# A change to a kernel

A Trainium2 kernel in raw Bass. Each change is traced through the code before it is run; then its result is given, and at the end why.

## The inputs

From the reference program:

~~~python
D_MODEL = 1024
BATCH = 1
SEQ = 256
DEPTH = 2
N_MIXERS = 2
N_MLA_LAYERS = (DEPTH + 1) // 2
N_SB_LAYERS = DEPTH // 2
BLOCK_Q = 128
EPS = 1e-6
MLA_HEADS = 8
MLA_Q_LORA = 384
MLA_KV_LORA = 256
MLA_NOPE = 128
MLA_ROPE = 64
MLA_V = 128
ROPE_THETA = 10000.0
POS_OFFSET_MAX = 4096
SB_HEADS = 8
SB_HEAD_DIM = D_MODEL // SB_HEADS
MEM_LEN = 256
MEM_HEADS = 4
MEM_HEAD_DIM = 128
D_FF = 4 * D_MODEL
NEG_BIG = -1e30
N_A_LAYERS = DEPTH // 2
N_B_LAYERS = DEPTH - N_A_LAYERS
ALPHA = (2.0 * DEPTH) ** 0.25
BETA = (8.0 * DEPTH) ** -0.25
LN_EPS = 1e-5
NEG_INF = -1e30
RET_HEADS = 4
RET_QK_DIM = D_MODEL // RET_HEADS
RET_V_DIM = 2 * D_MODEL // RET_HEADS
RET_CHUNK = 128
RET_IN = 2 * RET_HEADS * RET_QK_DIM + 2 * RET_HEADS * RET_V_DIM
NSA_HEADS = 16
NSA_GROUPS = 4
NSA_REP = NSA_HEADS // NSA_GROUPS
NSA_HEAD_DIM = D_MODEL // NSA_HEADS
N_BRANCH = 3
CMP_STRIDE = 16
CMP_LEN = 2 * CMP_STRIDE
CMP_HIDDEN = 256
SLC_BLOCK = 64
SLC_TOPK = 16
WINDOW = 512
Q_BLOCK = 128
def setup_inputs(seed=0):
    out = dict(first_inputs(seed))
    for name, value in second_inputs(seed + 1).items():
        if name != "x":
            out[name + "_2"] = value
    return out
def setup_inputs(seed=0):
    import zlib
    import numpy as np
    out = dict(_drawn_inputs(seed))
    spreads = {}
    factors = {'norm_mix': 3.725,
     'norm_cross': 8.0,
     'norm_mem': 7.554,
     'mla_g_q': 8.0,
     'mla_g_kv': 5.909,
     'ada_b_2': 3.32,
     'kv_ada_b_2': 29.213,
     'cmp_pe_2': 8.0,
     'cmp_b1_2': 62.566}
    for name, (base, spread) in spreads.items():
        noise = np.random.default_rng([zlib.crc32(name.encode()), seed]).standard_normal(out[name].shape)
        drawn = base * np.exp(spread * noise) if base else spread * noise
        out[name] = jnp.asarray(drawn.astype(out[name].dtype))
    for name, factor in factors.items():
        out[name] = (out[name] * factor).astype(out[name].dtype)
    return out
~~~

## The kernel

This version passes the check below. Parts that the changes do not touch are left out, as marked.

~~~python
import concourse.bass as bass
import numpy as np
from concourse import mybir
from contextlib import ExitStack
F32 = mybir.dt.float32
F32R = mybir.dt.float32r
I32 = mybir.dt.int32
U32 = mybir.dt.uint32
ALU = mybir.AluOpType
ACT = mybir.ActivationFunctionType
AX_X = mybir.AxisListType.X
P = 128
D = 1024
C = D // P
T = 256
TB = T // P
# ... lines 17 to 20 left out
MLA_H, Q_LORA, KV_LORA, NOPE, ROPE = 8, 384, 256, 128, 64
QC, KVC = Q_LORA // P, KV_LORA // P
SB_H, XA_H, HD = 8, 4, 128
# ... lines 24 to 28 left out
HC = PEER_H * 2
# ... lines 30 to 40 left out
HOT = 4
# ... lines 42 to 44 left out
BANKS = 4
# ... lines 46 to 49 left out
    for name, count in (("setup", 0), ("mla", 24), ("cross0", 6), ("mlp0", 16), ("sb", 8),
                        ("cross1", 6), ("mlp1", 16), ("retention", 16), ("groups", 12), ("route0", 18),
                        ("weigh0", T // 4), ("shared", 11), ("nsa", 9), ("route1", 18), ("weigh1", T // 4)):
# ... lines 53 to 55 left out
UNITS = first_units()
MODS = DEPTH * 48 + 16
def first_rows():
    start, n = {}, 0
    for name, count in (("mla", 4), ("cross0", 2), ("mlp0", FF), ("sb_values", C), ("sb", C), ("cross1", 2), ("mlp1", FF),
                        ("values", 2 * C), ("retention", 2 * C), ("experts0", P), ("compression", 4), ("nsa", 4), ("experts1", P)):
# ... lines 62 to 111 left out
    def up(self, k=1):
        self.n += k
        return self.n
def build(nc, I, out):
    with ExitStack() as ctx:
        def sb(name, shape, dt=F32):
            return ctx.enter_context(nc.sbuf_tensor(name, shape, dt))
        def sem(name):
            return ctx.enter_context(nc.semaphore(name))
        hT = sb("hT", [P, C, T])
        with ExitStack() as first_life:
            ring = first_life.enter_context(nc.sbuf_tensor("ring", [P, RING, PANEL], F32))
            xn = first_life.enter_context(nc.sbuf_tensor("xn", [P, C, T], F32))
# ... lines 125 to 128 left out
        x_high = sb("x_high", [P, C, T], F32R)
        x_low = sb("x_low", [P, C, T], F32R)
# ... lines 131 to 135 left out
        vecs = sb("vecs", [P, 3 * P])
        peT = sb("peT", [P, 2, CMP_LEN])
        mods = sb("mods", [P, MODS + 3 * C])
        shifts = mods[:, MODS:]
        cmp_w2 = sb("cmp_w2", [P, 2, 2, NSA_D])
        cmp_w2k = sb("cmp_w2k", [P, 2, 2, NSA_D])
        route = sb("route", [P, TB, 3, P])
# ... lines 143 to 147 left out
        std, rstd = spread[:, 0:2 * T], spread[:, 2 * T:4 * T]
# ... lines 149 to 161 left out
        V_MIX, V_CROSS, V_MEM, V_MLP, V_FINAL = 0, 16, 32, 48, 64
        V_GQ, V_GKV = 72, 75
        V_LNG, V_LNB, V_KVB, V_C = P, P + 32, P + 64, P + 80
        V_ADAB = 2 * P
        M_KV = 96
# ... lines 167 to 214 left out
        whole_x = sq[:, 0:C, :]
# ... lines 216 to 240 left out
        pqT = mem(HC, T)
        keysT = mem(HC, N_KEYS)
        score = [mem(HC, N_KEYS) for _ in range(TB)]
# ... lines 244 to 266 left out
        dve_step = sem("dve_step")
        act_step = sem("act_step")
        stats_done = sem("stats_done")
        mean_done = sem("mean_done")
        std_ready = sem("std_ready")
        centered = sem("centered")
# ... lines 273 to 278 stand in the diff
        ret_loaded = sem("ret_loaded")
        c_ready = sem("c_ready")
        trig_asked = sem("trig_asked")
        trig_ready = sem("trig_ready")
# ... lines 283 to 303 left out
        x_split = sem("x_split")
# ... lines 305 to 343 left out
        BANK_ORDER = (3, 0, 1, 2)
        def turned(b):
# ... lines 346 to 357 left out
        def _(sp):
# ... lines 359 to 362 left out
            def panels(count, issue, free):
                n0 = issued.n
                issued.up(count)
                looped = count >= 2 * RING and count % RING == 0
# ... lines 367 to 392 left out
            split, tile_freed = Count(), [None] * RING
# ... lines 394 to 429 left out
            sp.dma_start(hT[:, :, :], I["x"]).then_inc(x_loaded, 16)
            sp.dma_start(keep[:, :], I["keep_const"]).then_inc(const_loaded, 16)
            sp.dma_start(vecs[:, :], I["vectors"]).then_inc(vecs_loaded, 16)
# ... lines 433 to 483 left out
            def peer(l):
                column_tiles(I["peer_w_q_2"][l], 8)
                sp.wait_ge(unit_done, units.n - 7)
                sp.dma_start(keysT, I["peer_keys_2"][l]).then_inc(keys_loaded, 16)
                units.up(8)
                row_tiles(I["peer_u_2"][l], P)
                row_tiles(I["peer_v_2"][l], P)
                bare.up(P)
                units.up(2 + T // 4)
                panels_next()
# ... lines 494 to 547 left out
            for half in range(2):
                sp.wait_ge(out_ready, half + 1)
                sp.dma_start(out[:, 4 * half:4 * half + 4, :], hT[:, 4 * half:4 * half + 4, :]).then_inc(stored, 16)
            sp.wait_ge(stored, 32)
        @block.gpsimd
        def _(pool):
# ... lines 554 to 566 left out
        def _(pe):
            units, operands, loads = Count(), Count(), [0] * RING
            panels = Count()
            items, outs, hidden = Count(), Count(), Count()
            split, lifts, halved, earlies, cuts = Count(), Count(), Count(), Count(), Count()
# ... lines 572 to 585 left out
            def wait_operand():
                pe.wait_ge(operand_ready, operands.up())
# ... lines 588 to 637 left out
            def out_rows(count, src, dmas=1):
# ... lines 639 to 647 left out
                if count >= 2 * RING:
                    s0 = panels.n
# ... lines 650 to 656 left out
                    panels.up(count)
# ... lines 658 to 660 left out
            def column_products(dst, a, high, low, chunk_ready=None):
                pe.wait_ge(*high)
                for c in range(C):
                    if chunk_ready:
                        pe.wait_ge(*chunk_ready(c))
                    cols = w_high[:, a, c * P:(c + 1) * P]
                    nc.tensor.matmul(dst, cols, x_high[:, c, :], start=c == 0, stop=False)
                    nc.tensor.matmul(dst, cols, x_low[:, c, :], start=False, stop=False)
                pe.wait_ge(*low)
# ... lines 670 to 676 stand in the diff
                        q, a = k // 2, k % 2
# ... lines 678 to 691 stand in the diff
                units.up(count)
            def late_squares(to=7):
                for b in range(C // 2):
                    pe.wait_ge(h_squared, earlies.n * (C // 2) + b + 1)
# ... lines 696 to 698 left out
            def value_rows(first_bank, chunk_ready=None, beside=None):
                for k in range(C):
                    pe.wait_ge(high_ready, split.n + k + 1)
                    if chunk_ready:
                        pe.wait_ge(*chunk_ready(k))
                    for i, (x, w) in enumerate(((x_high, w_high), (x_low, w_high), (x_high, w_low))):
                        if i == 2:
                            pe.wait_ge(low_ready, split.n + k + 1)
# ... lines 707 to 712 left out
                    if beside:
                        beside(k)
                split.up(C)
            def split_token_rows(count):
                n0, m0, r0 = split.n, halved.n, cuts.n
                def tiles(j, opening=False):
                    for k in range(RING):
                        for half in range(2):
# ... lines 721 to 724 left out
                            for i, (x, w) in enumerate(((x_high, w_high), (x_low, w_high), (x_high, w_low))):
# ... lines 726 to 753 left out
            def attend(n, group, scores, turn, weigh, freed=(exp_done, 0)):
# ... lines 755 to 760 left out
                for i in range(n + 2):
                    if i + 1 < n:
                        begin(i + 1)
                    if 1 <= i <= n:
                        b = items.n + i - 1
                        pe.wait_ge(probs_ready, b + 1)
                        turn(i - 1, prob[:, b % 3, :], turned(b)).then_inc(probs_turned, 1)
# ... lines 768 to 892 left out
            def mla_weigh(p, *pT):
                for e in range(2):
                    cols = slice((2 * p + e) * HD, (2 * p + e + 1) * HD)
# ... lines 896 to 968 left out
            for g in range(2):
                for p in range(2):
# ... lines 971 to 973 left out
                    for e in range(2):
                        k = 2 * p + e
                        cols = slice((4 * g + k) * HD, (4 * g + k + 1) * HD)
                        nc.tensor.matmul(ps[:, 6 + p, e * T:(e + 1) * T], VT[:, 0, cols],
                                         sb_keep[:, 2 * g + p, e * T:(e + 1) * T], start=True, stop=True, skip_group_check=True)
                        mm = nc.tensor.matmul(ps[:, 6 + p, e * T + P:(e + 1) * T], VT[:, 1, cols],
# ... lines 980 to 987 left out
            def layer_norm(order=BANK_ORDER):
                for b in order:
                    wait_operand()
                    for c in (2 * b, 2 * b + 1):
                        mm = nc.tensor.matmul(ps[:, 7, 0:T], ones, hT[:, c, :], start=c == 2 * order[0],
                                              stop=c == 2 * order[-1] + 1)
                mm.then_inc(mean_done, 1)
                for b in range(C // 2):
                    pe.wait_ge(squared, norms.n * C // 2 + b + 1)
                    for c in (2 * b, 2 * b + 1):
                        mm = nc.tensor.matmul(ps[:, 7, 0:T], ones, sq[:, c, :], start=c == 0, stop=c == C - 1)
# ... lines 999 to 1006 stand in the diff
                    for i in range(4):
                        u = open_unit()
                        for k in range(4):
                            n = 4 * i + k
                            mm = nc.tensor.matmul(bank(u)[:, k * P:(k + 1) * P], pqT[:, n, b * P:(b + 1) * P],
# ... lines 1012 to 1014 left out
                t0, n0 = l * P, split.n
                u0 = UNITS[f"weigh{l}"]
# ... lines 1017 to 1037 left out
                for b in range(TB):
                    u = open_unit()
                    for k in range(3):
                        mm = nc.tensor.transpose(bank(u)[:, k * P:(k + 1) * P], route[:, b, k, :], ident)
# ... lines 1042 to 1091 left out
            pe.wait_ge(modulated, norms.n * C)
# ... lines 1093 to 1207 left out
        def _(act):
            stats, items, steps, relus = Count(), Count(), Count(), Count()
            split, pairs, row_highs, opens, halved = Count(), Count(), Count(), Count(), Count()
# ... lines 1211 to 1216 left out
            def exponentials(n, spans):
                a0, width = items.n, spans[-1][1]
                for i in range(n + 2):
                    if i >= 2:
                        a = a0 + i - 2
                        act.wait_ge(probs_turned, a + 1)
                        A(probT[:, a % 2, 0:width], turned(a)[:, 0:width], ACT.Copy).then_inc(turned_taken, 1)
                    if i < n:
                        a = a0 + i
                        act.wait_ge(exp_asked, a + 1)
                        for b, (lo, hi) in enumerate(spans):
                            ins = A(prob[:, a % 3, lo:hi], ps[:, 4 + a % 2, lo:hi], ACT.Exp,
                                    bias=small[:, 4 * (a % 2) + b:4 * (a % 2) + b + 1],
# ... lines 1230 to 1232 left out
            def pair_exponentials(n):
                a0 = items.n
                for i in range(n + 3):
# ... lines 1236 to 1239 left out
                    if i < n:
                        act.wait_ge(exp_asked, a0 + i + 1)
                        at = 4 * (i % 2)
                        for b, (lo, hi) in enumerate(CAUSAL_SPANS):
                            ins = A(prob_all[:, i % 4, lo:hi], pair_scores(i)[:, lo:hi], ACT.Exp,
                                    bias=small[:, at + b:at + b + 1], accum_out=small[:, at + 2 + b:at + 3 + b])
                        ins.then_inc(exp_done, 1)
                items.up(n)
            def cross_and_mlp(l, u0, rows0):
# ... lines 1249 to 1252 left out
                def opened(high):
                    act.wait_ge(panel_used, ROWS[f"cross{l}"] + 2)
                    high(0, 0, False)
                    for c in range(C):
                        act.wait_ge(h_ready, 2 * l * (C // 2) + c // 2 + 1)
                        A(x_high[:, c, :], hT[:, c, :], ACT.Copy,
                          scale=vecs[:, V_MLP + 8 * l + c:V_MLP + 8 * l + c + 1]).then_inc(x_rounded, 1)
                    high(1, 0, False)
                    for b in range(C // 2):
                        pair = slice(2 * b, 2 * b + 2)
                        A(sq[:, pair, :], hT[:, pair, :], ACT.Square).then_inc(h_squared, 1)
# ... lines 1264 to 1270 left out
            def high_columns(count, u0, tail=None, opened=None, first=None):
                n0, p0 = split.n, pairs.n
                def high(k, j, begun=True):
                    act.wait_ge(tile_loaded[k % RING], j * 32 + 16 * (n0 // RING + k // RING + 1))
                    if begun or k >= 2:
                        if k % 2 == 0:
                            act.wait_ge(tile_used, j * BANKS + (p0 + k // 2))
                        else:
                            act.wait_ge(unit_done, j * BANKS + (u0 + k // 2))
                    A(w_high[:, k % 2, :], tile_ring[:, k % RING, :], ACT.Copy).then_inc(high_ready, 1)
                def body(j, begun=True, ahead=True):
                    for q in range(BANKS):
                        for k in (2 * q + 2, 2 * q + 3):
                            if k < 2 * BANKS or ahead:
                                high(k, j, begun)
                        if first and not begun and q == 0:
                            first()
                        if tail:
                            tail(q, j, begun)
                if opened:
                    opened(high)
                else:
                    high(0, 0, False)
                    high(1, 0, False)
                n_it = count // BANKS
                body(0, False)
                if n_it > 2:
                    with act.Fori(1, n_it - 1) as j:
                        body(j)
                body(n_it - 1, ahead=False)
                split.up(2 * count)
                pairs.up(count)
            def token_rows(src, count, rows0, cleared):
                n0, r0, m0 = split.n, row_highs.n, halved.n
                def chunk(k, j):
                    A(x_high[:, k % RING, :], src[:, j * RING + k, :], ACT.Copy).then_inc(row_high, 1)
# ... lines 1307 to 1352 left out
            def behind_values(count, panel):
                def opened(high):
                    for k in range(2):
                        act.wait_ge(panel_used, panel + count - 1 + k)
                        high(k, 0, False)
                split.up(count)
                return opened
            def square_pairs(event):
                for b in range(C // 2):
                    act.wait_ge(h_ready, event * (C // 2) + b + 1)
                    pair = slice(2 * b, 2 * b + 2)
                    A(sq[:, pair, :], hT[:, pair, :], ACT.Square).then_inc(h_squared, 1)
# ... lines 1365 to 1367 left out
            for c in range(C):
                act.wait_ge(h_ready, C // 2 + c // 2 + 1)
                A(x_high[:, c, :], hT[:, c, :], ACT.Copy,
                  scale=vecs[:, V_MIX + 8 + c:V_MIX + 9 + c]).then_inc(x_rounded, 1)
# ... lines 1372 to 1379 left out
            high_columns(8, UNITS["sb"], opened=behind_values(C, panel))
            s0 = steps.up(8) - 8
            for i, b in enumerate(SB_ORDER):
# ... lines 1383 to 1388 left out
                A(sb_fail[:, b, :], sb_fail[:, b, :], ACT.Exp, scale=-1.0).then_inc(act_step, 1)
            for i, b in enumerate(SB_ORDER):
                act.wait_ge(act_step, s0 + i + i // 3 + 2)
                A(sb_fail[:, b, :], sb_fail[:, b, :], ACT.Ln, bias=1.0).then_inc(sb_logged, 1)
# ... lines 1393 to 1397 left out
            cross_and_mlp(1, UNITS["mlp1"], ROWS["mlp1"])
# ... lines 1399 to 1403 left out
            for c in range(C):
                act.wait_ge(final_normed, c + 1)
                for dst in (whole_x, x_high):
                    ins = A(dst[:, c, :], hT[:, c, :], ACT.Identity, bias=mods[:, c:c + 1], scale=mods[:, 8 + c:9 + c])
                ins.then_inc(final_shaped, 1)
                if c >= 3:
                    value_high(c - 1, panel)
# ... lines 1411 to 1417 stand in the diff
                    pair = slice(2 * b, 2 * b + 2)
                    A(sq[:, pair, :], hT[:, pair, :], ACT.Square).then_inc(squared, 1)
                deviation([D], eps_ln)
                if m is None:
# ... lines 1422 to 1434 stand in the diff
                    act.wait_ge(tile_loaded[k % RING], j * 16 + 16 * (n0 // RING + k // RING + 1))
                    if begun or k >= 2:
                        act.wait_ge(act_sums, j * RING + (t0 + k - 1))
                    A(w_high[:, k % 2, :], tile_ring[:, k % RING, :], ACT.Copy).then_inc(high_ready, 1)
# ... lines 1439 to 1445 left out
                def tiles(j):
                    for k in range(RING):
                        high(k + 2, j)
                        gelu(k, j)
                def rows_of(j, g):
                    own = range(HOT - ACT_ROWS[g % 2], HOT)
                    for k in own:
                        ins = A(hot_row[g % 2][:, k, :], iota, ACT.Abs,
                                bias=minus[:, 0, bass.ds(j * (2 * HOT * RING) + (HOT * g + k), 1)])
                    ins.then_inc(row_diff, 1)
                    act.wait_ge(row_diff, j * (2 * RING) + (l * T // HOT + g + 1))
                    for k in own:
                        tok_k = bass.ds(j * (2 * HOT * RING) + (HOT * g + k), 1)
                        ins = A(hot_row[g % 2][:, k, :], hot_row[g % 2][:, k, :], ACT.Relu, bias=slots[:, 2, tok_k],
                                scale=minus[:, 1, tok_k])
                    ins.then_inc(act_row_hot, 1)
                def weigh_tiles(j, ahead=True):
                    for k in range(RING):
                        high(WEIGH_FROM + k + 2, j)
# ... lines 1465 to 1469 left out
                act.wait_ge(unit_done, UNITS[f"route{l}"] + 8)
                for k in range(2):
                    high(k, 0, begun=False)
# ... lines 1473 to 1476 left out
                A(route[:, :, 2, :], route[:, :, 2, :], ACT.Exp).then_inc(pick_exp, 1)
# ... lines 1478 to 1486 left out
                for k in range(RING):
                    if k + 2 < RING:
                        high(P - RING + k + 2, 0)
                    gelu_apart(P - RING + k, 0)
                split.up(P)
                token_rows(gates, P, ROWS[f"experts{l}"], (gate_merged, m0 + P - WEIGH_FROM))
            high_columns(16, UNITS["retention"], opened=behind_values(2 * C, panel))
            act.wait_ge(unit_taken, UNITS["groups"])
            A(gT, gT, ACT.Silu).then_inc(silu_ready, 1)
# ... lines 1496 to 1502 stand in the diff
                act.wait_ge(panel_used, ROWS["compression"] + 2 * (c + 1))
                A(hid_rows[:, c, :], ps[0:NSA_G * N_CMP, 4 + c, 0:CMP_HID], ACT.Gelu_apprx_tanh).then_inc(cmp_ready, 1)
            act.wait_ge(unit_taken, UNITS["nsa"] + 5)
            A(gate, gate, ACT.Sigmoid).then_inc(silu_ready, 1)
            act.wait_ge(pick_scored, 1)
# ... lines 1508 to 1514 stand in the diff
        def _(v):
            units, steps, means, items, outs = (Count() for _ in range(5))
            operands, silus, picks = (Count() for _ in range(3))
            stds, bare, residuals = Count(), Count(), Count()
            split, row_highs, lifts, halved = Count(), Count(), Count(), Count()
            V = nc.vector
            def settle(k=1):
                v.wait_ge(dve_step, steps.up(k))
# ... lines 1523 to 1534 left out
            def copy_pair(dst):
                return lambda i, u: V.tensor_copy(dst[:, bass.ds(i * 2, 2), :], bank2(u))
            def copy_tokens(dst):
                return lambda i, u: V.tensor_copy(dst[:, :, bass.ds(i * 256, 256)], bank2(u))
            def low_columns(count, op, done=unit_done, taken=unit_taken, looped=True, beside=None, opened=None, first=None):
                n0, u0 = split.n, units.n
                def low(k, j):
                    v.wait_ge(high_ready, j * (2 * BANKS) + (n0 + k + 1))
                    V.tensor_tensor(w_low[:, k % 2, :], tile_ring[:, k % RING, :], w_high[:, k % 2, :].bitcast(F32),
                                    ALU.subtract).then_inc(low_ready, 1)
                def body(j, ahead=True, first=None):
                    for q in range(BANKS):
                        for k in (2 * q + 2, 2 * q + 3):
                            if k < 2 * BANKS or ahead:
                                low(k, j)
                        if first and q == 0:
                            first()
                        v.wait_ge(done, j * BANKS + (u0 + q + 1))
                        op(j * BANKS + q, u0 + q if looped else u0 + j * BANKS + q).then_inc(taken, 1)
                        if beside:
                            beside(q, j)
                if opened:
                    opened(low)
                else:
                    low(0, 0)
                    low(1, 0)
                n_it = count // BANKS
                if looped:
                    if first:
                        body(0, first=first)
                    with v.Fori(1 if first else 0, n_it - 1) as j:
                        body(j)
                else:
                    for j in range(n_it - 1):
                        body(j)
                body(n_it - 1, ahead=False)
                split.up(2 * count)
                units.up(count)
            def token_rows(src, count, beside=None):
                n0, r0, m0 = split.n, row_highs.n, halved.n
                def chunk(k, j):
                    v.wait_ge(row_high, j * RING + (r0 + k + 1))
                    V.tensor_tensor(x_low[:, k % RING, :], src[:, j * RING + k, :], x_high[:, k % RING, :].bitcast(F32),
                                    ALU.subtract).then_inc(x_cut, 1)
                def low(k, cols):
                    return V.tensor_tensor(w_low[:, k % 2, cols], tile_ring[:, k, cols], w_high[:, k % 2, cols].bitcast(F32),
                                           ALU.subtract)
                def body(j, ahead=True):
                    for k in range(RING):
                        v.wait_ge(half_high, j * RING + (m0 + k + 1))
                        low(k, slice(0, 512)).then_inc(half_low, 1)
                        v.wait_ge(high_ready, j * RING + (n0 + k + 1))
                        low(k, slice(512, D)).then_inc(low_ready, 1)
# ... lines 1588 to 1598 left out
            def lift_sums(panels):
                v.wait_ge(panel_used, bare.up(panels))
# ... lines 1601 to 1616 left out
            def value_low(k):
                n = split.n + k
                v.wait_ge(high_ready, n + 1)
                V.tensor_tensor(w_low[:, k % 2, :], tile_ring[:, n % RING, :], w_high[:, k % 2, :].bitcast(F32),
                                ALU.subtract).then_inc(low_ready, 1)
            def operand(ins):
                operands.up()
                return ins.then_inc(operand_ready, 1)
# ... lines 1625 to 1627 left out
            def rms_apply(dst, src, col, chunks=C):
                v.wait_ge(std_ready, stds.up())
                V.reciprocal(rstd[:, 0:T], std[:, 0:T]).then_inc(dve_step, 1)
# ... lines 1631 to 1635 left out
            def residual(panels):
                v.wait_ge(panel_used, bare.up(panels))
# ... lines 1638 to 1665 left out
            def lift_turned(i):
                b = items.n + i
                v.wait_ge(probs_turned, b + 1)
                V.tensor_copy(probT[:, b % 2, 0:3 * P], turned(b)[:, 0:3 * P]).then_inc(turned_taken, 1)
# ... lines 1670 to 1707 left out
            V.tensor_scalar(turns, turns, wide, None, ALU.add).then_inc(dve_step, 1)
            settle()
            V.tensor_scalar(turns, turns, -wide, None, ALU.add).then_inc(dve_step, 1)
# ... lines 1711 to 1714 left out
            for part in (c1, c2, c3):
                V.scalar_tensor_tensor(pos_f, turns, -part, pos_f, ALU.mult, ALU.add).then_inc(dve_step, 1)
# ... lines 1717 to 1720 left out
            V.scalar_tensor_tensor(trig[:, 0, :], pos_f, float(np.pi / 2), over, ALU.add, ALU.add).then_inc(dve_step, 1)
# ... lines 1722 to 1736 left out
            V.reciprocal(rstd[:, :], std[:, :]).then_inc(dve_step, 1)
# ... lines 1738 to 1744 left out
            for i in range(4):
                scale = float((NOPE + ROPE) ** -0.5)
# ... lines 1747 to 1764 left out
            for i in range(5):
# ... lines 1766 to 1777 left out
                ins = V.tensor_tensor(dst, dst, pe_tmp[:, 0:T], ALU.add)
# ... lines 1779 to 1781 left out
            operand(ins)
# ... lines 1783 to 1786 left out
            def modulation(a):
                m0 = made.n
                each = a * RING
                def beside(k, j):
                    for i in range(a):
# ... lines 1792 to 1794 left out
                        V.scalar_tensor_tensor(z, z, 1.0, c_wide, ALU.mult, ALU.mult,
                                               accum_out=mods[:, bass.ds(m, 1)]).then_inc(mod_used, 1)
                return beside
            def modulations():
                v.wait_ge(mod_used, MODS)
                V.tensor_tensor(mods[:, 0:M_KV], mods[:, 0:M_KV], vecs[:, V_ADAB:V_ADAB + M_KV], ALU.add).then_inc(dve_step, 1)
                V.tensor_tensor(mods[:, M_KV:MODS], mods[:, M_KV:MODS], vecs[:, V_KVB:V_KVB + 16], ALU.add).then_inc(dve_step, 1)
                settle(2)
                for m in (8, 32, 56, 80, M_KV + 8):
                    ins = V.tensor_scalar(mods[:, m:m + 8], mods[:, m:m + 8], 1.0, None, ALU.add)
                ins.then_inc(dve_step, 1)
                settle()
                after = [(n, m, slice(n * C, (n + 1) * C)) for n, m in enumerate((24, M_KV, 48 + 24))]
                for n, m, cols in after:
                    ins = V.tensor_tensor(shifts[:, cols], vecs[:, V_LNB + 8 * n:V_LNB + 8 * n + 8], mods[:, m + 8:m + 16], ALU.mult)
# ... lines 1810 to 1816 stand in the diff
                square(hT[:, :, :])
                take(2, copy_pair(KT))
                operand(rms_apply(xn, hT, V_CROSS + 8 * l))
                take(2, copy_tokens(VT))
                take(2, scaled_pair(QT, float(HD ** -0.5)))
                softmax_heads(XA_H, FULL_SPANS)
                assert units.n == UNITS[f"mlp{l}"]
                u0 = units.n
                def opened(low):
                    v.wait_ge(panel_used, bare.up(2))
                    def pair_of(b):
                        pair = hT[:, 2 * b:2 * b + 2, :]
                        V.tensor_tensor(pair, ps[:, 4 + b, :].rearrange("p (a t) -> p a t", t=T), pair,
                                        ALU.add).then_inc(h_ready, 1)
                    def x_low_of(c):
                        v.wait_ge(x_rounded, 2 * l * C + c + 1)
                        V.scalar_tensor_tensor(x_low[:, c, :], hT[:, c, :], vecs[:, V_MLP + 8 * l + c:V_MLP + 8 * l + c + 1],
                                               x_high[:, c, :].bitcast(F32), ALU.mult, ALU.subtract).then_inc(x_split, 1)
                    pair_of(0)
                    low(0, 0)
                    for b in range(1, C // 2):
                        pair_of(b)
                        x_low_of(2 * b - 2)
                        x_low_of(2 * b - 1)
                    x_low_of(C - 2)
                    x_low_of(C - 1)
                    low(1, 0)
                def scale_ready():
                    v.wait_ge(std_ready, stds.up())
                    V.reciprocal(rstd[:, 0:T], std[:, 0:T]).then_inc(dve_step, 1)
                    settle()
                per_token = rstd[:, 0:T].unsqueeze(1).broadcast_to([P, 2, T])
# ... lines 1849 to 1864 left out
            def sb_x_low(c):
                v.wait_ge(x_rounded, C + c + 1)
                V.scalar_tensor_tensor(x_low[:, c, :], hT[:, c, :], vecs[:, V_MIX + 8 + c:V_MIX + 9 + c],
                                       x_high[:, c, :].bitcast(F32), ALU.mult, ALU.subtract).then_inc(x_split, 1)
# ... lines 1869 to 1903 left out
            for i, b in enumerate(SB_ORDER):
# ... lines 1905 to 1909 left out
                V.scalar_tensor_tensor(sb_fail[:, b, :], sb_keep[:, b, :], 2.0, ps[:, b, :],
                                       ALU.mult, ALU.subtract).then_inc(sb_folded, 1)
            for i, b in enumerate(SB_ORDER):
                v.wait_ge(sb_logged, i + 1)
                if b >= 4:
                    ins = V.scalar_tensor_tensor(sb_fail[:, b, :], ps[:, b, :], 0.0, sb_fail[:, b, :], ALU.max, ALU.add)
                else:
                    ins = V.tensor_tensor(sb_fail[:, b, :], sb_keep[:, b, :], sb_fail[:, b, :], ALU.add)
# ... lines 1918 to 1928 left out
            V.reciprocal(rstd[:, 0:T], std[:, 0:T]).then_inc(dve_step, 1)
            settle()
            def final_norm(c):
                V.scalar_tensor_tensor(hT[:, c, :], hT[:, c, :], vecs[:, V_FINAL + c:V_FINAL + c + 1], rstd[:, 0:T],
                                       ALU.mult, ALU.mult).then_inc(final_normed, 1)
            def final_low(c):
                v.wait_ge(final_shaped, c + 1)
                V.tensor_tensor(x_low[:, c, :], whole_x[:, c, :], x_high[:, c, :].bitcast(F32), ALU.subtract).then_inc(x_split, 1)
# ... lines 1937 to 1943 left out
                    value_low(c - 1)
            value_low(C - 1)
            def modulate(m, dst=xn):
                for c in range(C):
# ... lines 1948 to 1954 stand in the diff
                    lift_sums(panels)
                else:
                    v.wait_ge(panel_used, bare.up(panels))
                for b in range(4) if turned else BANK_ORDER:
                    if turned and b % 2 == 0:
                        v.wait_ge(sums_turned, 2 * lifts.n + b // 2 - 1)
                    for c in (2 * b, 2 * b + 1):
                        ins = V.scalar_tensor_tensor(hT[:, c, :], ps[:, b if turned else 4 + b, (c % 2) * T:(c % 2 + 1) * T],
                                                     mods[:, g + c:g + c + 1], hT[:, c, :], ALU.mult, ALU.add)
                    operand(ins)
                v.wait_ge(operand_ready, operands.n)
                v.wait_ge(mean_done, means.up())
                V.tensor_scalar(rstd[:, T:2 * T], ps[:, 7, 0:T], 1.0 / D, None, ALU.mult).then_inc(dve_step, 1)
                settle()
                mean = rstd[:, T:2 * T].unsqueeze(1).broadcast_to([P, 2, T])
                for b in range(C // 2):
                    pair = hT[:, 2 * b:2 * b + 2, :]
                    V.tensor_tensor(pair, pair, mean, ALU.subtract).then_inc(centered, 1)
# ... lines 1973 to 1997 stand in the diff
                    V.tensor_tensor(w_low[:, k % 2, :], tile_ring[:, k % RING, :], w_high[:, k % 2, :].bitcast(F32),
                                    ALU.subtract).then_inc(low_ready, 1)
                def tile():
                    low(tiles.up() - 1)
# ... lines 2002 to 2004 left out
                for _ in range(2):
# ... lines 2006 to 2031 left out
                for b in range(TB):
# ... lines 2033 to 2035 left out
                    for part in range(2):
                        hs = slice(PEER_H // 2 * part, PEER_H // 2 * (part + 1))
                        V.tensor_tensor(comb[:, hs, :].rearrange("p h (a b) -> p h a b", b=TOPK),
                                        pairs[:, hs, 0, :].unsqueeze(3).broadcast_to([P, PEER_H // 2, TOPK, TOPK]),
                                        pairs[:, hs, 1, :].unsqueeze(2).broadcast_to([P, PEER_H // 2, TOPK, TOPK]),
                                        ALU.add).then_inc(dve_step, 1)
# ... lines 2042 to 2051 left out
                    for c in range(2):
                        idx = top_i.rearrange("p (h c) k -> p h c k", c=2)[:, :, c, :]
                        for part in range(2):
# ... lines 2055 to 2066 left out
                            V.tensor_reduce(route[:, b, c, P // 2 * part:P // 2 * (part + 1)], own, AX_X, ALU.add).then_inc(dve_step, 1)
# ... lines 2068 to 2091 left out
                V.tensor_reduce(total, w, AX_X, ALU.add).then_inc(dve_step, 1)
# ... lines 2093 to 2108 left out
                def rows_of(j, g):
                    t = j * (2 * HOT * RING) + HOT * g
                    cols = slots[:, 1, bass.ds(t, HOT)].unsqueeze(2).broadcast_to([P, HOT, P])
# ... lines 2112 to 2182 left out
            def lift_behind(low):
                low(0, 0)
                lift_side(1)
                low(1, 0)
            low_columns(16, rotated_or_gate, looped=False, opened=lift_behind)
            for h in range(RET_H):
                take(1, lambda _, u: V.tensor_tensor(probT[:, 0, 0:3 * P], bank(u)[:, 0:3 * P], decay[:, h, :], ALU.mult))
                take(2, lambda i, u: V.tensor_copy(oT[:, 4 * h + 2 * i:4 * h + 2 * i + 2, :], bank2(u)))
            v.wait_ge(unit_taken, units.n)
            for h in range(RET_H):
                own = oT[:, 4 * h:4 * h + 4, :]
                v.wait_ge(mean_done, means.up())
                ins = V.tensor_scalar(rstd[:, (h % 2) * T:(h % 2 + 1) * T], ps[:, 7, 0:T], 1.0 / RET_DV, None, ALU.mult)
                if h < RET_H - 1:
                    operand(ins)
# ... lines 2198 to 2201 left out
                V.tensor_tensor(own, own, rstd[:, (h % 2) * T:(h % 2 + 1) * T].unsqueeze(1).broadcast_to([P, 4, T]),
                                ALU.subtract).then_inc(dve_step, 1)
# ... lines 2204 to 2206 left out
            for h in range(RET_H):
                own = oT[:, 4 * h:4 * h + 4, :]
                v.wait_ge(std_ready, stds.up())
                V.reciprocal(rstd[:, 0:T], std[:, 0:T]).then_inc(dve_step, 1)
# ... lines 2211 to 2213 left out
                V.tensor_tensor(own, own, rstd[:, 0:T].unsqueeze(1).broadcast_to([P, 4, T]), ALU.mult).then_inc(dve_step, 1)
                settle()
                ins = V.tensor_tensor(own, own, gT[:, 4 * h:4 * h + 4, :], ALU.mult)
                if h < RET_H - 1:
                    ins.then_inc(dve_step, 1)
# ... lines 2219 to 2227 stand in the diff
                take(2, lambda i, u: V.tensor_copy(raw[:, c, 2 * i:2 * i + 2, :], bank2(u)))
            for kT, vt in ((kT_slc, v_slc), (kT_win, v_win)):
                take(1, lambda i, u: V.tensor_copy(kT, bank2(u)))
                take(1, lambda i, u: V.tensor_copy(vt, bank2(u)))
            v.wait_ge(unit_taken, units.n)
            v.wait_ge(pe_loaded, 64)
            for c in range(2):
                for g in range(NSA_G):
                    for odd in range(2):
                        half = slice(odd * NSA_D, (odd + 1) * NSA_D)
                        mine = g // 2 * 2 + (g % 2 ^ odd)
                        for part in range(2):
# ... lines 2240 to 2242 left out
                            ins = V.tensor_tensor(
                                blk[half, c, at // 2:at // 2 + CMP_STRIDE // 2, g * N_CMP:(g + 1) * N_CMP], src[:, odd, :, :],
                                pe_term.unsqueeze(2).broadcast_to([NSA_D, CMP_STRIDE // 2, N_CMP]), ALU.add)
            operand(ins)
# ... lines 2247 to 2257 left out
            operand(modulate(48))
# ... lines 2259 to 2263 left out
            take(2, lambda i, u: V.tensor_tensor(
                slot[:, :, 8 * i:8 * i + 8, :],
                bank(u)[:, 0:TB * 8 * N_CMP].rearrange("p (b h n) -> p b h n", b=TB, n=N_CMP), open_to, ALU.add))
# ... lines 2267 to 2269 left out
            V.tensor_tensor(slot, slot, pick_top.unsqueeze(3).broadcast_to(wide), ALU.subtract).then_inc(pick_scored, 1)
            v.wait_ge(pick_raised, 1)
            V.tensor_reduce(pick_sum, slot, AX_X, ALU.add).then_inc(dve_step, 1)
# ... lines 2273 to 2286 left out
            take(2, copy_pair(pickT))
            def nsa_gate(i):
                pair, e, kind = i // 4, i % 2, i // 2 % 2
# ... lines 2290 to 2298 stand in the diff
         "xa_w_o", "mlp_w_in", "mlp_w_out", "c_2", "ada_b_2", "ln_g_2", "ln_b_2", "ret_w_in_2",
         "ret_w_o_2", "kv_ada_b_2", "nsa_w_kv_2", "cmp_pe_2", "cmp_w1_2", "cmp_b1_2", "cmp_w2_2",
         "nsa_w_in_2", "nsa_w_o_2", "peer_w_q_2", "peer_keys_2", "peer_u_2", "peer_v_2"]
def laid_out(inputs):
# ... lines 2303 to 2317 left out
    turned = [inputs["ada_w_2"][0].T, inputs["ada_w_2"][1].T, inputs["kv_ada_w_2"].T]
    arrays["mod_w"] = np.ascontiguousarray(np.concatenate(turned, axis=0))
# ... lines 2320 to 2332 left out
~~~

## The check

Each version is built for the chip and then run in the instruction-level simulator with its race detector on. The run must end, and the outputs must be finite and agree with the reference within bounds. A version can fail by a data race, a semaphore race, a deadlock, NaN or inf, wrong values, a read of memory that it has not written, or a refusal by the build. The simulator fills memory that was never written with NaN and refuses most reads of bytes that still belong to an earlier tile. The race detector takes semaphore waits and drains, with what follows from them, as order. Queue order serves between TensorE's matmuls and transposes, except in the row-tile case below; on another engine it does not order a compute instruction's write after an earlier compute instruction's read, whatever the distance. It also counts as data races, when nothing orders them, two engines on one PSUM bank and 32-partition quadrant, reads included; two matmuls from different row tiles of one tiling mode into one bank and quadrant; and two Pool instructions in which different Q7 cores both read or both write the same 16 partitions, the cores being counted from each operand's start partition. A wait on an engine's compute instruction covers its earlier compute instructions. Most reads of SBUF or PSUM bytes last written under another tensor's name are refused, padding included.

## Change 1, to the kernel above

~~~diff
--- before.py
+++ after.py
@@ -273,6 +273,7 @@
         squared = sem("squared")
         normed = sem("normed")
         modulated = sem("modulated")
+        ln_cut = sem("ln_cut")
         mod_loaded = [sem(f"mod_loaded{s}") for s in range(RING)]
         mod_used = sem("mod_used")
         c_loaded = sem("c_loaded")
@@ -670,7 +671,7 @@
                 for c in range(C):
                     mm = nc.tensor.matmul(dst, w_low[:, a, c * P:(c + 1) * P], x_high[:, c, :], start=False, stop=c == C - 1)
                 return mm
-            def split_columns(count, early=None):
+            def split_columns(count, early=None, split_chunk=None):
                 n0, u0 = split.n, units.n
                 def four_units(j, early=None):
                     for k in range(2 * BANKS):
@@ -678,14 +679,14 @@
                         if a == 0:
                             pe.wait_ge(unit_taken, j * BANKS + (u0 + q - BANKS + 1))
                         at = j * (2 * BANKS) + (n0 + k + 1)
-                        chunk_ready = early and k == 0 and (lambda c: (x_split, earlies.n * C + c + 1))
+                        chunk_ready = early and k == 0 and (split_chunk or (lambda c: (x_split, earlies.n * C + c + 1)))
                         column_products(ps[:, (u0 + q) % BANKS, a * T:(a + 1) * T], a, (high_ready, at), (low_ready, at),
                                         chunk_ready).then_inc((tile_used, unit_done)[a], 1)
-                        if early and k == 1:
+                        if early and k == 1 and not split_chunk:
                             early()
                 if early:
                     four_units(0, early)
-                    earlies.up()
+                    earlies.up(0 if split_chunk else 1)
                 with pe.Fori(1 if early else 0, count // BANKS) as j:
                     four_units(j)
                 split.up(2 * count)
@@ -999,8 +1000,7 @@
                 mm.then_inc(stats_done, 1)
                 norms.up()
             def peer(l):
-                wait_operand()
-                split_columns(8)
+                split_columns(8, early=True, split_chunk=lambda c: (ln_cut, l * C + c + 1))
                 pe.wait_ge(keys_loaded, 16 * (l + 1))
                 all_taken()
                 for b in range(TB):
@@ -1411,7 +1411,7 @@
             for k in range(C - 1, 2 * C):
                 value_high(k, panel)
             norms = Count()
-            def layer_norm(m=None, high=False):
+            def layer_norm(m=None):
                 n = norms.up() - 1
                 for b in range(C // 2):
                     act.wait_ge(centered, n * C // 2 + b + 1)
@@ -1422,13 +1422,19 @@
                     return
                 for c in range(C):
                     act.wait_ge(normed, n * C + c + 1)
-                    by = dict(bias=shifts[:, n * C + c:n * C + c + 1], scale=mods[:, m + 8 + c:m + 9 + c])
-                    ins = A((whole_x if high else xn)[:, c, :], hT[:, c, :], ACT.Identity, **by)
-                    if high:
-                        ins = A(x_high[:, c, :], hT[:, c, :], ACT.Identity, **by)
-                    ins.then_inc(modulated, 1)
+                    A(xn[:, c, :], hT[:, c, :], ACT.Identity, bias=shifts[:, n * C + c:n * C + c + 1],
+                      scale=mods[:, m + 8 + c:m + 9 + c]).then_inc(modulated, 1)
+            def rounded_norm(n):
+                def opened(high):
+                    high(0, 0, False)
+                    high(1, 0, False)
+                    for c in range(C):
+                        act.wait_ge(normed, n * C + c + 1)
+                        A(x_high[:, c, :], whole_x[:, c, :], ACT.Identity,
+                          bias=shifts[:, n * C + c:n * C + c + 1]).then_inc(modulated, 1)
+                return opened
             def peer(l):
-                high_columns(8, UNITS[f"route{l}"])
+                high_columns(8, UNITS[f"route{l}"], opened=rounded_norm(2 * l))
                 t0, n0, u0 = l * P, split.n, UNITS[f"weigh{l}"]
                 m0 = l * (2 + P - WEIGH_FROM) + 2
                 def high(k, j, begun=True):
@@ -1496,7 +1502,7 @@
             for h in range(RET_H):
                 deviation([RET_DV], eps_ln)
             token_rows(oT, 2 * C, ROWS["retention"], (heads_ready, 1))
-            layer_norm(24, high=True)
+            layer_norm()
             peer(0)
             layer_norm(M_KV)
             for c in range(2):
@@ -1508,7 +1514,7 @@
             A(pick[:, :, :, 0:N_CMP], pick[:, :, :, 0:N_CMP], ACT.Exp).then_inc(pick_raised, 1)
             pair_exponentials(2 * NSA_H)
             opens.up()
-            layer_norm(48 + 24, high=True)
+            layer_norm()
             peer(1)
             layer_norm()
         @block.vector
@@ -1810,7 +1816,10 @@
                 ins.then_inc(dve_step, 1)
                 settle()
                 for n, m, cols in after:
-                    ins = V.tensor_tensor(shifts[:, cols], shifts[:, cols], mods[:, m:m + 8], ALU.add)
+                    V.tensor_tensor(shifts[:, cols], shifts[:, cols], mods[:, m:m + 8], ALU.add)
+                for n, m, _ in after[0::2]:
+                    ins = V.tensor_tensor(mods[:, m + 8:m + 16], mods[:, m + 8:m + 16],
+                                          vecs[:, V_LNG + 8 * n:V_LNG + 8 * n + 8], ALU.mult)
                 ins.then_inc(dve_step, 1)
                 settle()
             def cross_and_mlp(l):
@@ -1948,7 +1957,35 @@
                     ins = V.tensor_scalar(dst[:, c, :], hT[:, c, :], mods[:, m + 8 + c:m + 9 + c], mods[:, m + c:m + c + 1],
                                           ALU.mult, ALU.add)
                 return ins
-            def layer_norm(g, n, panels, high=False, turned=False):
+            def normed_chunk(n, c):
+                return V.scalar_tensor_tensor(hT[:, c, :], hT[:, c, :], vecs[:, V_LNG + 8 * n + c:V_LNG + 8 * n + c + 1],
+                                              rstd[:, 0:T], ALU.mult, ALU.mult)
+            def shifted_chunk(n, c):
+                return V.tensor_scalar(hT[:, c, :], hT[:, c, :], vecs[:, V_LNB + 8 * n + c:V_LNB + 8 * n + c + 1],
+                                       None, ALU.add)
+            def split_norm(n, m):
+                def shaped(c):
+                    V.scalar_tensor_tensor(whole_x[:, c, :], hT[:, c, :], mods[:, m + 8 + c:m + 9 + c], rstd[:, 0:T],
+                                           ALU.mult, ALU.mult).then_inc(normed, 1)
+                def opened(low):
+                    shaped(0)
+                    shaped(1)
+                    for c in range(C):
+                        if c + 2 < C:
+                            shaped(c + 2)
+                        v.wait_ge(modulated, n * C + c + 1)
+                        V.scalar_tensor_tensor(x_low[:, c, :], whole_x[:, c, :], shifts[:, n * C + c:n * C + c + 1],
+                                               x_high[:, c, :].bitcast(F32), ALU.add, ALU.subtract).then_inc(ln_cut, 1)
+                        if c == 4:
+                            low(0, 0)
+                    low(1, 0)
+                def whole_chunk(q, j):
+                    c = j * BANKS + q
+                    normed_chunk(n, c).then_inc(dve_step, 1)
+                    settle()
+                    shifted_chunk(n, c)
+                return opened, whole_chunk
+            def layer_norm(g, n, panels, split=False, turned=False):
                 V.tensor_scalar(hT[:, :, :], hT[:, :, :], ALPHA, None, ALU.mult).then_inc(dve_step, 1)
                 settle()
                 if turned:
@@ -1973,25 +2010,22 @@
                 v.wait_ge(std_ready, stds.up())
                 V.reciprocal(rstd[:, 0:T], std[:, 0:T]).then_inc(dve_step, 1)
                 settle()
+                if split:
+                    return
                 for c in range(C):
-                    V.scalar_tensor_tensor(hT[:, c, :], hT[:, c, :], vecs[:, V_LNG + 8 * n + c:V_LNG + 8 * n + c + 1],
-                                           rstd[:, 0:T], ALU.mult, ALU.mult).then_inc(normed, 1)
+                    normed_chunk(n, c).then_inc(normed, 1)
                 if n < 3:
                     for c in range(C):
                         v.wait_ge(modulated, n * C + c + 1)
-                        if high:
-                            ins = V.tensor_tensor(x_low[:, c, :], whole_x[:, c, :], x_high[:, c, :].bitcast(F32), ALU.subtract)
-                    if high:
-                        operand(ins)
                 v.wait_ge(normed, n * C + C)
                 for c in range(C):
-                    ins = V.tensor_scalar(hT[:, c, :], hT[:, c, :], vecs[:, V_LNB + 8 * n + c:V_LNB + 8 * n + c + 1],
-                                          None, ALU.add)
+                    ins = shifted_chunk(n, c)
                     if n == 3 and c % 4 == 3:
                         ins.then_inc(out_ready, 1)
                 return ins
-            def peer(l):
-                low_columns(8, copy_pair(pqT))
+            def peer(l, norm):
+                opened, whole_chunk = norm
+                low_columns(8, copy_pair(pqT), looped=False, opened=opened, beside=whole_chunk)
                 n0, tiles = split.n, Count()
                 def low(k, j=0):
                     v.wait_ge(high_ready, j * RING + (n0 + k + 1))
@@ -2219,9 +2253,8 @@
                     settle()
             ins.then_inc(heads_ready, 1)
             token_rows(oT, 2 * C)
-            layer_norm(16, 0, 2 * C, high=True, turned=True).then_inc(dve_step, 1)
-            settle()
-            peer(0)
+            layer_norm(16, 0, 2 * C, split=True, turned=True)
+            peer(0, split_norm(0, 24))
             layer_norm(40, 1, P, turned=True).then_inc(dve_step, 1)
             settle()
             for c in range(2):
@@ -2290,9 +2323,8 @@
                 at = 3 * (8 * (pair // 4) + 4 * e + pair % 4) + 1 + kind
                 return lambda b: gate[:, b, at:at + 1]
             attend_pairs(2 * NSA_H, nsa_gate, 7, 4, lambda k: V.tensor_copy(oT[:, k, :], ps[:, 7, (k % 2) * T:(k % 2 + 1) * T]))
-            layer_norm(48 + 16, 2, 4, high=True).then_inc(dve_step, 1)
-            settle()
-            peer(1)
+            layer_norm(48 + 16, 2, 4, split=True)
+            peer(1, split_norm(2, 48 + 24))
             layer_norm(48 + 40, 3, P, turned=True)
 NAMES = ["x", "mem", "positions", "norm_mix", "norm_cross", "norm_mem", "norm_mlp", "norm_final", "mla_w_dkv",
          "mla_g_q", "mla_g_kv", "mla_w_uq", "mla_w_ukv", "mla_w_o", "sb_w_qkv", "sb_w_o", "xa_w_q", "xa_w_kv",
~~~

### Trace

1. Hunks in order.
 - A new semaphore `ln_cut`.
 - PE `split_columns` gains `split_chunk`. With it the first product waits on the given pair, `early()` is not called, and `earlies` goes up by 0.
 - PE `peer` drops `wait_operand()` and opens with `early=True` and `ln_cut` thresholds `l * C + c + 1`.
 - ACT `layer_norm` loses `high`. The new `rounded_norm(n)` becomes the `opened` of the route columns and writes `x_high` from `whole_x` plus `shifts`. The ACT calls for norms 0 and 2 become `layer_norm()`.
 - `modulations` multiplies `mods[m+8:m+16]` by `V_LNG` for norms 0 and 2.
 - VectorE gains `normed_chunk`, `shifted_chunk` and `split_norm`. `layer_norm(split=True)` returns after the reciprocal. `peer` takes `opened` and `whole_chunk` with `looped=False`.
 - The two VectorE call sites drop `.then_inc(dve_step, 1)` and `settle()`.

2. Is `ln_cut` counted rightly? VectorE increments it once per chunk in `opened`: 8 for norm 0, then 8 for norm 2. PE waits for 1..8 with l = 0 and 9..16 with l = 1. All increments come from one engine, in order. The counts agree.

3. Do the operand counts stay paired? VectorE lost one `operand(ins)` per peer and PE lost one `wait_operand()` per peer. The four per norm (`operand(ins)` against `wait_operand()` for each b) are untouched. Balanced.

4. `normed` and `modulated`. `shaped` gives `normed` 8 increments for n = 0, `normed_chunk(...).then_inc(normed, 1)` gives 8 for n = 1, `shaped` 8 for n = 2, and `normed_chunk` 8 for n = 3. The thresholds `n * C + c + 1` therefore hold: 1..8, 9..16, 17..24. `modulated` gets 8 from `rounded_norm(0)`, 8 from `layer_norm(M_KV)`, and 8 from `rounded_norm(2)`. ACT's own `norms` still goes up on the early return, so M_KV sees n = 1, and `rounded_norm(2 * l)` supplies 0 and 2.

5. `dve_step`. The call sites drop one increment and one settle each. `whole_chunk` adds one of each per chunk, 8 per peer. `looped=False` makes both trips Python-unrolled: `range(1)` gives j = 0, then `body(1, ahead=False)`. Chunks are 0..3 and 4..7. The unit argument is u0 + 4j + q, which matches the waited `u0 + q + 1` plus 4j. `copy_pair` receives integers 0..7, as it already does in the integer-numbered last body of the looped form.

6. PE loop. `four_units(0, early)` covers k = 0..7, and `Fori(1, 2)` one further trip of 8: 16 tiles, 8 units. For k = 0 the lambda is used; for k = 1 the guard `and not split_chunk` keeps `True` from being called. In the Fori trip `early` is None, so no chunk waits occur. `split.up(16)` and `units.up(8)` are unchanged.

7. Can the opening deadlock? ACT: `high(0)`, `high(1)` need only loaded tiles, then `normed` 1. VectorE: `shaped(0)`, `shaped(1)`, `shaped(2)`, then it waits for `modulated` 1, which ACT reaches after `normed` 1. Middle trip c = 4: `shaped(6)`, wait 5, the cut, then `low(0, 0)`, whose `high_ready` was given already. At c = 6 and 7 no further `shaped` is issued; all eight are out by c = 5. `low(1, 0)` follows. PE's k = 0 takes the eight `ln_cut` values, then `low_ready`. `low(2)` needs ACT's `high(2)`, which needs `tile_used` from k = 0. PE's k = 0 needs nothing later on VectorE. No cycle.

8. Is `w_high` overwritten too early, since `high(0)` and `high(1)` now precede the `normed` waits? ACT has just passed `deviation`, and PE's statistics carry `mm.then_inc(stats_done, 1)`. VectorE's reciprocal waits for `std_ready` and ACT's squares wait for `centered`. `deviation`'s body is left out, but the variance it turns into `std` is the sum PE signals with `stats_done`. A wait on PE's statistics covers PE's earlier reads of `w_high` and `x_high`, and `centered` covers VectorE's earlier reads of both. Closed on that reading.

9. `whole_x` is `sq[:, 0:C, :]`, and its writer moves from ACT to VectorE. ACT wrote the squares and PE read them for the sum; VectorE writes only after `std_ready`, which follows `stats_done`. The tensor name is the same. ACT reads after `normed`; VectorE's read in the cut comes after `modulated`, which ACT gives after `normed`, so the VectorE write is complete too. The next squares write waits on `centered` of the following norm, after all these reads.

10. `hT` hazard: `shaped(c)` reads centred `hT` and `whole_chunk` later writes it, on one VectorE queue that does not order a write after a read. `opened` waits for `modulated` of all eight chunks first, each of which follows `normed` for that chunk, so every read has ended. Centring before `shaped`: ACT's squares wait on all four `centered`, and `std_ready` follows them. Inside `whole_chunk` the settle parts `normed_chunk` from `shifted_chunk`. The Trainium skill warns that VectorE's pipeline flush does not make a same-engine read-after-write safe; the settle is the semaphore wait that is needed.

11. The last `shifted_chunk(n, 7)` has no increment. Is it complete before the next norm's `ALPHA` multiply? Later VectorE waits cover earlier instructions: the route stage contains `V.tensor_reduce(total, ...).then_inc(dve_step, 1)` and other signalled steps, and the `tensor_reduce` of `route` data reaches ACT and PE before expert sums return. Covered.

12. `rstd[:, 0:T]` now lives through eight units. It is settled before `if split: return`. VectorE's printed operations in those units write `pqT`, `w_low` and `hT`; SP writes `keysT`. `rstd` is a slice of `spread`; `pqT` and `keysT` come from `mem`, whose body is left out, so an overlap cannot be read from the print. Nothing printed writes `rstd` there.

13. PSUM: norm 0 reads banks 0..3 on VectorE (`turned`), which PE refills in unit 0. PE's first product waits for `ln_cut`, issued after those reads were waited on through `operand_ready`. The two halves of a bank are consecutive groups, as before. The `x_low` write is behind `std_ready`, past PE's earlier reads.

14. Arithmetic. Old: h·g·rstd·(1+s) + (lnb·(1+s) + shift). New: h·[(1+s)·g]·rstd plus the same `shifts`. `after[0::2]` picks (0, 24) and (2, 72), altering `mods[32:40]` and `mods[80:88]`. The first `shifts` loop, which needs the unmultiplied scale, is settled before it. Norm 1 keeps its plain scale at 104..111. `whole_chunk` still restores h·g·rstd + lnb, with the original `vecs`. Could a marked-only-last increment leave the `shifts` writes open? The settle on a later VectorE instruction covers them. The cut gives (whole + shift) − x_high, the same split.

15. Legality: `[P, 1]` fp32 scalars in SBUF, all operands on 128 partitions from partition 0, and the `F32R` outputs are of the kind already written by both engines. Nothing here is a new operand class.

16. Weighing. No printed count, order or formula breaks. The riskiest new access is `whole_chunk` overwriting `hT` in place after `shaped` read it; `v.wait_ge(modulated, n * C + c + 1)` closes it. The remaining doubt lies in the unseen placement of `mem` against `spread`. A pass is forecast.

Verdict before the run: it passes the check (chance of passing: 86 in 100).

### Result

The version passed the check. It also gave the right result on a Trainium2 chip.

## Why change 1 passed

A near version deadlocked:

~~~text
DeadlockException: Deadlock detected!
simulate(): machine quiescent with 20 timeline(s) still parked — deadlock:
  core 0 I-13449: parked on SemWait { wait: SyncWait { sync_type: semaphore, id: 184, ant_name: Some("high_ready"), wait_mode: sem_ge_imm, wait_value: Some(225), wait_reg: None }, receive_overhead_ns: 7 }
  core 0 I-16317: parked on SemWait { wait: SyncWait { sync_type: semaphore, id: 96, ant_name: Some("barrier_Pool_Activation_PE_DVE_SP_gather"), wait_mode: sem_ge_imm, wait_value: Some(4), wait_reg: None }, receive_overhead_ns: 8 }
[cut]
~~~

From that version to this one:

~~~diff
--- before.py
+++ after.py
@@ -1412,5 +1412,5 @@
                 value_high(k, panel)
             norms = Count()
-            def layer_norm(m=None, high=False):
+            def layer_norm(m=None):
                 n = norms.up() - 1
                 for b in range(C // 2):
@@ -1423,12 +1423,17 @@
                 for c in range(C):
                     act.wait_ge(normed, n * C + c + 1)
-                    shift = shifts[:, n * C + c:n * C + c + 1]
-                    if high:
-                        ins = A(x_high[:, c, :], whole_x[:, c, :], ACT.Identity, bias=shift)
-                    else:
-                        ins = A(xn[:, c, :], hT[:, c, :], ACT.Identity, bias=shift, scale=mods[:, m + 8 + c:m + 9 + c])
-                    ins.then_inc(modulated, 1)
+                    A(xn[:, c, :], hT[:, c, :], ACT.Identity, bias=shifts[:, n * C + c:n * C + c + 1],
+                      scale=mods[:, m + 8 + c:m + 9 + c]).then_inc(modulated, 1)
+            def rounded_norm(n):
+                def opened(high):
+                    high(0, 0, False)
+                    high(1, 0, False)
+                    for c in range(C):
+                        act.wait_ge(normed, n * C + c + 1)
+                        A(x_high[:, c, :], whole_x[:, c, :], ACT.Identity,
+                          bias=shifts[:, n * C + c:n * C + c + 1]).then_inc(modulated, 1)
+                return opened
             def peer(l):
-                high_columns(8, UNITS[f"route{l}"])
+                high_columns(8, UNITS[f"route{l}"], opened=rounded_norm(2 * l))
                 t0, n0, u0 = l * P, split.n, UNITS[f"weigh{l}"]
                 m0 = l * (2 + P - WEIGH_FROM) + 2
@@ -1498,5 +1503,5 @@
                 deviation([RET_DV], eps_ln)
             token_rows(oT, 2 * C, ROWS["retention"], (heads_ready, 1))
-            layer_norm(24, high=True)
+            layer_norm()
             peer(0)
             layer_norm(M_KV)
@@ -1510,5 +1515,5 @@
             pair_exponentials(2 * NSA_H)
             opens.up()
-            layer_norm(48 + 24, high=True)
+            layer_norm()
             peer(1)
             layer_norm()
~~~

The easiest place to break is the opening of the route columns. VectorE's `opened` reaches `low(0, 0)` at c = 4, when `shaped` has run only for chunks 0 to 6, so `normed` stands 7 above its base. `low` waits for `high_ready`; `shaped(7)` comes after it, in trip c = 5. ACT must therefore give `high_ready` before it waits for the eighth `normed`. In this version `rounded_norm` does so: `high(0, 0, False)` and `high(1, 0, False)` stand before the loop with `act.wait_ge(normed, n * C + c + 1)`, and they wait only for `tile_loaded`.

In the near version ACT rounded all eight chunks inside `layer_norm(24, high=True)`, and `peer(0)` issued `high(0)` only afterwards. ACT then waits for `normed` 8, which needs `shaped(7)`, which stands behind `low(0, 0)`, which waits for ACT. The message shows I-13449 parked on `high_ready` at 225. It names neither engine nor line. VectorE's `low(0, 0)` and PE's first product of the route, whose `column_products` opens with `pe.wait_ge(*high)`, wait for the same value of `high_ready`, so the entry may be either's; both stand behind the `high(0)` that ACT never reaches. The barrier wait is a consequence. The deciding rule comes from the code: each engine's stream stops at an unmet wait.

The trace in hindsight. The forecast was right. Step 7 decided it: "all eight are out by c = 5" and "whose `high_ready` was given already" both recount correctly, and the second is exactly what the near version lacked. One detail in step 13 is false: PE does not refill banks 0..3 "in unit 0", since a unit writes the one bank `(u0 + q) % BANKS`, so the four banks are refilled over the first four units. The wait that the step names stands before all of them, so its conclusion holds. Step 16 named the `hT` overwrite as the riskiest access; that hazard is closed by the `modulated` wait, but the near run shows the order in step 7 was the tighter place. Step 8 rested on the left-out body of `deviation`, step 11 partly on left-out waits in the route stage, and step 12 on the unprinted `mem`. The simulator pass settles these doubts for the checker, and the separate chip run gave the right result.

To carry over. When two engines' work is interleaved with a lookahead, count how many signals the one has issued at each of its waits, and check that the other's signal for that wait comes before any wait of its own that needs more.
